# A change to a kernel

A Trainium2 kernel in Tile for eight cores. Each change is traced through the code before it is run; then its result is given, and at the end why.

## The inputs

From the reference program:

~~~python
D_MODEL = 2048
BATCH = 1
SEQ = 256
DEPTH = 2
CHUNK = 64
N_EVEN = (DEPTH + 1) // 2
N_ODD = DEPTH // 2
A_HEADS = 8
A_DK = 128
A_DV = 128
A_WIDTH = A_HEADS * A_DV
B_GROUPS = 8
B_GROUP_DIM = 128
B_WIDTH = B_GROUPS * B_GROUP_DIM
SGU_BLOCK = 128
AB_IN = 4 * A_WIDTH + 2 * B_WIDTH
AB_MIX = A_WIDTH + B_WIDTH
C_HEADS = 32
C_KV_HEADS = 4
C_GROUP = C_HEADS // C_KV_HEADS
HEAD_DIM = 64
WINDOW = 128
WINDOW_CHUNKS = WINDOW // CHUNK
KW = WINDOW_CHUNKS * CHUNK
QKV_DIM = (C_HEADS + 2 * C_KV_HEADS) * HEAD_DIM
ATTN_SCALE = HEAD_DIM ** -0.5
NUM_BUCKETS = 32
MAX_DISTANCE = 128
D_FF = -(-8 * D_MODEL // (3 * 256)) * 256
EPS = 1e-6
kernel_name = "hybrid_hgrn2_sgu_swa_sink_trunk"
_drawn_inputs = setup_float32
def setup_float32(seed: int = 0) -> dict:
    key = jax.random.key(0)
    ks = jax.random.split(key, 17)
    f32 = jnp.float32
    nrm = lambda k, shape, s: jax.random.normal(k, shape, f32) * s
    return {
        "x": nrm(ks[0], (BATCH, SEQ, D_MODEL), 1.0),
        "mix_norm": 1.0 + nrm(ks[1], (DEPTH, D_MODEL), 0.02),
        "ffn_norm": 1.0 + nrm(ks[2], (DEPTH, D_MODEL), 0.02),
        "final_norm": 1.0 + nrm(ks[3], (D_MODEL,), 0.02),
        "w_ab_in": nrm(ks[4], (N_EVEN, D_MODEL, AB_IN), D_MODEL ** -0.5),
        "a_lb_raw": nrm(ks[5], (N_EVEN, A_HEADS * A_DK), 1.0),
        "a_out_norm": 1.0 + nrm(ks[6], (N_EVEN, A_WIDTH), 0.02),
        "b_v_norm": 1.0 + nrm(ks[7], (N_EVEN, B_WIDTH), 0.02),
        "b_spatial_w": nrm(ks[8], (N_EVEN, B_GROUPS, SGU_BLOCK, SGU_BLOCK), SGU_BLOCK ** -0.5),
        "b_spatial_b": 1.0 + nrm(ks[9], (N_EVEN, B_GROUPS, SGU_BLOCK), 0.1),
        "w_ab_out": nrm(ks[10], (N_EVEN, AB_MIX, D_MODEL), AB_MIX ** -0.5),
        "w_qkv": nrm(ks[11], (N_ODD, D_MODEL, QKV_DIM), D_MODEL ** -0.5),
        "c_sinks": nrm(ks[12], (N_ODD, C_HEADS), 0.5),
        "w_c_out": nrm(ks[13], (N_ODD, C_HEADS * HEAD_DIM, D_MODEL), (C_HEADS * HEAD_DIM) ** -0.5),
        "rel_bias": nrm(ks[14], (NUM_BUCKETS, C_HEADS), 0.5),
        "w_ffn_in": nrm(ks[15], (DEPTH, D_MODEL, 2 * D_FF), D_MODEL ** -0.5),
        "w_ffn_out": nrm(ks[16], (DEPTH, D_FF, D_MODEL), D_FF ** -0.5),
    }
def setup_float32(seed=0):
    import zlib
    import numpy as np
    out = dict(_drawn_inputs(seed))
    spreads = {}
    factors = {'mix_norm': 2.891,
     'ffn_norm': 8.621,
     'final_norm': 25.416,
     'a_out_norm': 18.354,
     'b_v_norm': 22.985,
     'c_sinks': 179.03,
     'b_spatial_b': 3.789,
     'rel_bias': 8.0}
    for name, (base, spread) in spreads.items():
        noise = np.random.default_rng([zlib.crc32(name.encode()), seed]).standard_normal(out[name].shape)
        drawn = base * np.exp(spread * noise) if base else spread * noise
        out[name] = __import__('jax').numpy.asarray(drawn.astype(out[name].dtype))
    for name, factor in factors.items():
        out[name] = (out[name] * factor).astype(out[name].dtype)
    return out
def setup_inputs():
    return {k: jnp.asarray(v).astype(jnp.bfloat16) for k, v in setup_float32(0).items()}
~~~

## The kernel

This version passes the check below.

~~~python
import contextlib
import math
import ml_dtypes
import numpy as np
import concourse.bass as bass
import concourse.tile as tile
from concourse import mybir
BF = mybir.dt.bfloat16
F32 = mybir.dt.float32
ALU = mybir.AluOpType
ACTF = mybir.ActivationFunctionType
AX = mybir.AxisListType
DEP_NOSYNC = mybir.DependencyInfo(mybir.DependencyClass.NoSync, mybir.DependencyReason.DATA)
DEP_SYNC = mybir.DependencyInfo(mybir.DependencyClass.Sync, mybir.DependencyReason.DATA)
D = 2048
FF = 704
EPS = 1e-6
NEG = -1e30
LEVELS = [1, 2, 4, 8, 16, 32, 64]
MAX_WEIGHT_DMAS = 3
def input_shard_spec():
    c = ("core_a", "core_b", "hbm")
    return {
        "ffn_norm": (None, c),
        "final_norm": (c,),
        "a_out_norm": (None, c),
        "b_v_norm": (None, c),
        "b_spatial_w": (None, c, None, None),
        "b_spatial_b": (None, c, None),
        "w_ab_out": (None, None, c),
        "c_sinks": (None, c),
        "w_c_out": (None, None, c),
        "rel_bias": (None, c),
        "w_ffn_out": (None, c, None),
    }
def _bucket(rel):
    n = np.abs(rel)
    nf = np.maximum(n, 1).astype(np.float32)
    large = 8 + (np.log(nf / np.float32(8)) / np.float32(math.log(16)) * np.float32(8)).astype(np.int32)
    large = np.minimum(large, 15)
    return np.where(rel > 0, 16, 0) + np.where(n < 8, n, large)
def _tables():
    bf = ml_dtypes.bfloat16
    eye = np.eye(128, dtype=np.float32)
    s = np.arange(128)[:, None]
    t = np.arange(128)[None, :]
    masks = np.zeros((128, 8, 128), np.float32)
    masks[:, 0] = eye
    for i, m in enumerate(LEVELS):
        masks[:, i + 1] = (s // (2 * m) == t // (2 * m)) & (s % (2 * m) < m) & (t % (2 * m) >= m)
    u = np.arange(320)
    onehot = (np.arange(32)[:, None] == _bucket(127 - u)[None, :]).astype(np.float32)
    return masks.reshape(128, 1024).astype(bf), onehot.astype(bf)
SEM = 160
DMA_ISSUE, DMA_START, DMA_DONE = 390, 1100, 900
SEND_START, SEND_DONE = 600, 700
TABLE_LOAD = 1283
class Base:
    def __init__(self, name, make, tag=None, bufs=1, span=None):
        self.name, self.make, self.tag, self.bufs, self.span = name, make, tag, bufs, span
        self.real = None
        self.writers, self.readers = [], []
        self.uses = 0
    def get(self):
        if self.real is None:
            self.real = self.make()
        return self.real
class Lazy:
    def __init__(self, base, steps=()):
        self.base, self.steps = base, steps
    def _add(self, f):
        return Lazy(self.base, self.steps + (f,))
    def __getitem__(self, key):
        return self._add(lambda a: a[key])
    def rearrange(self, *p, **k):
        return self._add(lambda a: a.rearrange(*p, **k))
    def unsqueeze(self, d):
        return self._add(lambda a: a.unsqueeze(d))
    def to_broadcast(self, sh):
        return self._add(lambda a: a.to_broadcast(sh))
    def get(self):
        a = self.base.get()
        for f in self.steps:
            a = f(a)
        return a
def _get(v):
    if isinstance(v, Lazy):
        return v.get()
    return v
class Op:
    __slots__ = ("eng", "fn", "dur", "kind", "size", "table", "preds", "succs", "first", "touch", "prio", "cls", "end", "start", "npred", "tail", "idx")
class Recorder:
    def __init__(self):
        self.ops = []
        self.cls = 0
        self.tiles = []
    def tile(self, name, make, tag=None, bufs=1, span=None):
        b = Base(name, make, tag, bufs, span)
        if span is not None:
            b.under = [o for o in self.tiles if o.span is not None and o.span[0] < span[1] and span[0] < o.span[1]]
        self.tiles.append(b)
        return Lazy(b)
    def add(self, eng, fn, dur, writes, reads, kind="op", size=0, table=None, after=()):
        op = Op()
        op.eng, op.fn, op.dur, op.kind, op.size, op.table = eng, fn, dur, kind, size, table
        op.cls, op.idx = self.cls, len(self.ops)
        op.preds, op.succs = {}, []
        op.first, op.touch = [], []
        def dep(p, data):
            if p is not op:
                op.preds[p.idx] = op.preds.get(p.idx, False) or data
        for p in after:
            dep(p, False)
        wb, rb = [], []
        for v in reads:
            if isinstance(v, Lazy) and v.base not in rb:
                rb.append(v.base)
        for v in writes:
            if isinstance(v, Lazy) and v.base not in wb:
                wb.append(v.base)
        for b in rb:
            for p in b.writers:
                dep(p, True)
        for b in wb:
            if not b.writers and b.span is not None:
                for o in b.under:
                    for p in o.writers + o.readers:
                        dep(p, True)
            if not b.writers and b.tag is not None:
                op.first.append(b)
            if b.readers:
                for p in b.readers:
                    dep(p, True)
                for p in b.writers:
                    dep(p, False)
                b.writers, b.readers = [op], []
            else:
                for p in b.writers:
                    if p.eng == eng:
                        dep(p, False)
                b.writers.append(op)
        for b in rb:
            if b not in wb:
                b.readers.append(op)
        for b in set(rb + wb):
            b.uses += 1
            op.touch.append(b)
        self.ops.append(op)
        return op
    def run(self, warm):
        ops = self.ops
        for op in ops:
            op.npred = len(op.preds)
            for p in op.preds:
                ops[p].succs.append(op)
        for op in reversed(ops):
            lat = op.dur + (4000 if op.kind == "send" else 2000 if op.kind == "dma" else SEM)
            op.tail = lat + max((o.tail for o in op.succs if o.preds[op.idx]), default=0)
            op.prio = op.tail + op.cls * 1000000
        free = {}
        dma_free = 0.0
        table = None
        live = {}
        released = {}
        sp_next = 0
        sp_order = [o for o in ops if o.eng == "SP"]
        ready = [o for o in ops if o.npred == 0]
        n = 0
        order = []
        while ready:
            best = {}
            for o in ready:
                if o.eng == "SP" and o is not sp_order[sp_next]:
                    continue
                t = free.get(o.eng, 0.0)
                for p, data in o.preds.items():
                    q = ops[p]
                    if data:
                        t = max(t, q.end + (SEM if q.eng != o.eng or q.kind != "op" else 40))
                ok = True
                for b in o.first:
                    if live.get(b.tag, 0) >= b.bufs:
                        ok = False
                    else:
                        rel = released.get(b.tag, [])
                        if len(rel) >= b.bufs - live.get(b.tag, 0) and rel:
                            t = max(t, sorted(rel)[-(b.bufs - live.get(b.tag, 0))] + 100)
                if ok:
                    best.setdefault(o.eng, []).append((t, o))
            choice = None
            for e, c in best.items():
                t0 = min(t for t, _ in c)
                t, o = max(((t, o) for t, o in c if t <= t0 + 60), key=lambda v: (v[1].prio, -v[1].idx))
                if choice is None or t < choice[0]:
                    choice = (t, o)
            assert choice is not None, "no operation can run"
            t, o = choice
            ready.remove(o)
            if o.eng == "PE":
                gap = t - free.get("PE", 0.0)
                if gap > 700:
                    warm((gap - 500) * 0.75)
            dur = o.dur
            if o.eng == "ACT" and o.table is not None and o.table != table:
                table = o.table
                dur += TABLE_LOAD
            free[o.eng] = t + dur
            o.start, o.end = t, t + dur
            if o.kind == "dma":
                dma_free = max(t + DMA_START, dma_free) + o.size
                o.end = dma_free + DMA_DONE
            elif o.kind == "send":
                dma_free = max(t + SEND_START, dma_free) + o.size
                o.end = dma_free + SEND_DONE
            if o.eng == "SP":
                sp_next += 1
            for b in o.first:
                live[b.tag] = live.get(b.tag, 0) + 1
            for b in o.touch:
                b.uses -= 1
                if b.uses == 0 and b.tag is not None:
                    live[b.tag] -= 1
                    released.setdefault(b.tag, []).append(o.end)
            o.fn()
            order.append(o)
            for q in o.succs:
                q.npred -= 1
                if q.npred == 0:
                    ready.append(q)
            n += 1
        assert n == len(ops)
class Eng:
    def __init__(self, rec, name, eng, base, per):
        self.rec, self.name, self.eng, self.base, self.per = rec, name, eng, base, per
    def __call__(self, n, speed=1.0, table=None, after=(), dur=None, rw=False):
        me = self
        class Call:
            def __getattr__(self, method):
                def record(*args, **kw):
                    outs = [kw[k] for k in ("out", "accum_out") if k in kw]
                    rest = list(args)
                    if "out" not in kw:
                        outs.append(rest[0])
                        ins = rest[1:]
                    else:
                        ins = rest
                    ins = ins + [v for k, v in kw.items() if k not in ("out", "accum_out")]
                    if rw:
                        ins = ins + outs
                    def fn():
                        getattr(me.eng, method)(*[_get(a) for a in args], **{k: _get(v) for k, v in kw.items()})
                    d = dur if dur is not None else me.base + n * me.per * speed + (93 if "accum_out" in kw else 0)
                    return me.rec.add(me.name, fn, d, outs, ins, table=table, after=after)
                return record
        return Call()
def kernel(tc, ins, outs):
    nc = tc.nc
    out = outs[0]
    masks_np, onehot_np = _tables()
    t_masks = nc.inline_tensor(masks_np, name="t_masks")
    t_onehot = nc.inline_tensor(onehot_np, name="t_onehot")
    pid = nc.sync.partition_id()
    T = nc.tensor
    rec = Recorder()
    with contextlib.ExitStack() as es:
        cpool = es.enter_context(tc.sbuf_pool(name="const", bufs=1))
        rp = es.enter_context(tc.sbuf_pool(name="recv", bufs=1))
        bpool = es.enter_context(tc.sbuf_pool(name="big", bufs=1))
        apool = es.enter_context(tc.sbuf_pool(name="act", bufs=2))
        pp = es.enter_context(tc.psum_pool(name="ps", bufs=7))
        def bank():
            return rec.tile("bank", lambda: pp.tile([128, 512], F32, name="bank", tag="bank", bufs=7), "bank", 7)
        def bank_bf():
            return rec.tile("bank", lambda: pp.tile([128, 1024], BF, name="bank", tag="bank", bufs=7), "bank", 7)
        def const(shape, dt, name):
            return rec.tile(name, lambda: cpool.tile(shape, dt, name=name))
        def big(shape, dt, name, off):
            size = math.prod(shape[1:]) * (4 if dt == F32 else 2)
            return rec.tile(name, lambda: bpool.tile(shape, dt, name=name, offset=off * 1024), span=(off * 1024, off * 1024 + size))
        def act(shape, dt, name, tag=None, bufs=2):
            tag = tag or name
            return rec.tile(name, lambda: apool.tile(shape, dt, name=name, tag=tag, bufs=bufs), tag, bufs)
        dummy_w = cpool.tile([128, 512], BF, name="dummy_w")
        dummy_b = pp.tile([128, 512], F32, name="dummy_b", tag="dummy", bufs=1)
        def warm(ns):
            for _ in range(int(ns // 262)):
                T.matmul(dummy_b[:], dummy_w[:, 0:128], dummy_w[:], start=True, stop=True)
        wq_list, wq_last, sp_ops = [], [None], []
        def wdma(dst, src, size, throttle=True):
            after = []
            if throttle and len(sp_ops) >= MAX_WEIGHT_DMAS:
                after = [sp_ops[-MAX_WEIGHT_DMAS]]
            def fn():
                i = nc.sync.dma_start(out=_get(dst), in_=src)
                if throttle:
                    if len(wq_list) >= MAX_WEIGHT_DMAS:
                        tc.add_manual_dep(i.ins, wq_list[-MAX_WEIGHT_DMAS].ins.name, DEP_SYNC, reason="throttle")
                    wq_list.append(i)
                if wq_last[0] is not None:
                    tc.add_manual_dep(i.ins, wq_last[0].ins.name, DEP_NOSYNC, reason="order")
                wq_last[0] = i
            o = rec.add("SP", fn, DMA_ISSUE, [dst], [], kind="dma", size=size * 1000)
            for p in after:
                o.preds[p.idx] = True
            if throttle:
                sp_ops.append(o)
            return o
        def mm(out_ap, pairs, n, first=True, last=True, check=False, cost=1.0, after=()):
            def fn():
                o = out_ap.get()
                for i, (l, r) in enumerate(pairs):
                    T.matmul(o, _get(l), _get(r), start=(first and i == 0), stop=(last and i == len(pairs) - 1), skip_group_check=check)
            return rec.add("PE", fn, len(pairs) * max(n * 0.52, 27) * cost, [out_ap], [v for p in pairs for v in p], after=after)
        def tr(items, n=128):
            def fn():
                for o, i, e in items:
                    T.transpose(_get(o), _get(i), _get(e))
            return rec.add("PE", fn, len(items) * 68, [o for o, _, _ in items], [v for _, i, e in items for v in (i, e)])
        recv = {}
        for h in (0, 1):
            for nm, shape, dt in ((f"mixg{h}", [128, 8, 256], BF), (f"xg{h}", [128, 8, 256], BF), (f"xss{h}", [128, 8], F32), (f"yss{h}", [128, 8], F32)):
                recv[nm] = rp.tile(shape, dt, name=nm)
        recv["vss"] = rp.tile([128, 16], F32, name="vss")
        recv_l = {}
        for nm, r in recv.items():
            recv_l[nm] = rec.tile(nm, lambda r=r: r)
        with tc.collective(replica_groups=[list(range(8))], sems=25, shared_outs=[r[:] for r in recv.values()]) as cc:
            sem_i = [0]
            def exchange(name, src, alltoall=False):
                key = name.replace("a2a", "mixg").replace("yg", "xg")
                dst = recv[key]
                def fn():
                    sem = cc.sems[sem_i[0]]
                    sem_i[0] += 1
                    if alltoall:
                        inc = cc.remote_dma_broadcast_einops(dst[:], src.get(), remote_sem=sem, rearrange="R p S f -> S p R f")
                    else:
                        d = dst[:].rearrange("p (r f) -> p r f", r=8) if len(dst.shape) == 2 else dst[:]
                        inc = cc.remote_dma_broadcast_einops(d, src.get(), remote_sem=sem, repeat="R p f -> S p R f")
                    cc.wait_inc(sem, inc, acquire=[dst[:]])
                rec.add("POOL", fn, 60, [recv_l[key]], [src], kind="send", size=1460 if dst.shape[-1] == 256 else 25)
                return recv_l[key]
            V = Eng(rec, "DVE", nc.vector, 70, 1.043)
            S = Eng(rec, "ACT", nc.scalar, 70, 0.834)
            G = Eng(rec, "POOL", nc.gpsimd, 100, 2.0)
            nc.vector.memset(dummy_w[:], 0.0)
            _record(rec, nc, ins, out, const, big, act, bank, bank_bf, wdma, mm, tr, exchange, V, S, G, pid, t_masks, t_onehot)
            E = mybir.EngineType
            with tc.manual_schedule(engines={E.PE, E.Activation, E.DVE, E.Pool}):
                rec.run(warm)
def _record(rec, nc, ins, out, const, big, act, bank, bank_bf, wdma, mm, tr, exchange, V, S, G, pid, t_masks, t_onehot):
    def t1k(name):
        return act([128, 256], F32, name, "t1k", 8)
    def t05(name):
        return act([128, 128], F32, name, "t05", 6)
    rec.cls = 9
    x_src = ins["x"][0].rearrange("(t p) d -> t p d", p=128)
    xt = [big([128, D], BF, f"x{t}", 32 + 4 * t) for t in (0, 1)]
    nrA = const([16, 128], BF, "nrA")
    rec.add("ACT", lambda: nc.scalar.dma_start(out=nrA.get(), in_=ins["mix_norm"][0].rearrange("(k p) -> k p", p=128)), 390, [nrA], [], kind="dma", size=25)
    for t in (0, 1):
        wdma(xt[t][:], x_src[t], 1.56, throttle=False)
    wab_src = ins["w_ab_in"][0].rearrange("(k p) (g c) -> g p k c", p=128, g=6)
    wab = {}
    def load_ab(g):
        for kh in (0, 1):
            w = big([128, 8, 128], BF, f"wab{g}{kh}", g * 4 + kh * 2)
            wdma(w[:], wab_src[g][:, kh * 8:kh * 8 + 8, bass.ds(pid * 128, 128)], 1.46)
            for k in range(8):
                wab[g, kh * 8 + k] = w[:, k, :]
    load_ab(1)
    load_ab(0)
    load_ab(5)
    load_ab(2)
    masks = const([128, 1024], BF, "masks")
    wdma(masks[:], t_masks[:], 0.8, False)
    load_ab(3)
    load_ab(4)
    nrB = const([7, 128], BF, "nrB")
    wdma(nrB[0:2, :], ins["ffn_norm"][0].rearrange("(j p) -> j p", p=128), .01, False)
    wdma(nrB[2:4, :], ins["mix_norm"][1].rearrange("(j p) -> j p", p=128)[bass.ds(pid * 2, 2), :], .01, False)
    wdma(nrB[4:6, :], ins["ffn_norm"][1].rearrange("(j p) -> j p", p=128), .01, False)
    wdma(nrB[6:7, :], ins["a_out_norm"][:, :], .01, False)
    swr = const([128, 128], BF, "swr")
    wdma(swr[:], ins["b_spatial_w"][0, 0], .18, False)
    sbr = const([1, 128], BF, "sbr")
    wdma(sbr[:], ins["b_spatial_b"][0], .01, False)
    vnb = const([128, 128], BF, "vnb")
    wdma(vnb[:], ins["b_v_norm"][0:1, :].to_broadcast([128, 128]), .18, False)
    xown = big([128, 2, 256], BF, "xown", 108)
    wdma(xown[:], ins["x"][0].rearrange("(t p) d -> p t d", p=128)[:, :, bass.ds(pid * 256, 256)], .36, False)
    onehot = const([32, 320], BF, "onehot")
    wdma(onehot[:], t_onehot[:], .06, False)
    relb = const([32, 4], BF, "relb")
    wdma(relb[:], ins["rel_bias"][:, :], .01, False)
    wabo_src = ins["w_ab_out"][0].rearrange("(a s p) n -> p a s n", p=128, a=2)
    wabo = []
    for a in (0, 1):
        w = big([128, 8, 256], BF, f"wabo{a}", 24 + 4 * a)
        wdma(w[:], wabo_src[:, a], 1.58)
        wabo.append(w)
    def load_ffn_in(l, off):
        src = ins["w_ffn_in"][l].rearrange("(k p) (u c) -> u p k c", p=128, u=2)
        a, b = {}, {}
        for u in (0, 1):
            for kh in (0, 1):
                w = big([128, 8, 256], BF, f"wfa{l}{u}{kh}", off + u * 8 + kh * 4)
                wdma(w[:], src[u][:, kh * 8:kh * 8 + 8, bass.ds(pid * FF, 256)], 1.58)
                for k in range(8):
                    for j in (0, 1):
                        a[u, kh * 8 + k, j] = w[:, k, j * 128:j * 128 + 128]
        for kh in range(4):
            ks = slice(kh * 4, kh * 4 + 4)
            w = big([128, 4, 896], BF, f"wfb{l}{kh}", off + 16 + kh * 7)
            wdma(w[:, :, 0:448], src[0][:, ks, bass.ds(pid * FF + 256, 448)], 1.39)
            wdma(w[:, :, 512:896], src[1][:, ks, bass.ds(pid * FF + 256, 384)], 1.19)
            wdma(w[:, :, 448:512], src[1][:, ks, bass.ds(pid * FF + 640, 64)], .37)
            for k in range(4):
                for c in range(7):
                    b[kh * 4 + k, c] = w[:, k, c * 128:c * 128 + 128]
        return a, b
    def load_ffn_out(l, off):
        r = []
        src = ins["w_ffn_out"][l]
        for k in range(6):
            w = big([128, D], BF, f"wfo{l}{k}", off + 4 * k)
            n = 128 if k < 5 else 64
            wdma(w[0:n, :], src[k * 128:k * 128 + n, :], 1.58 * n / 128)
            r.append(w)
        return r
    ones_f = const([128, 128], F32, "ones_f")
    ones_b = const([128, 128], BF, "ones_b")
    eye_b = const([128, 128], BF, "eye_b")
    eye_f = const([128, 128], F32, "eye_f")
    mhalf = const([128, 2], F32, "mhalf")
    warm = const([128, 1], F32, "warm")
    G(0, dur=140).memset(ones_b[:], 1.0)
    G(0, dur=300).affine_select(out=eye_b[:], in_=ones_b[:], pattern=[[-1, 128]], compare_op=ALU.is_equal, fill=0.0, base=0, channel_multiplier=1)
    G(0, dur=140).memset(ones_f[:], 1.0)
    G(0, dur=50).memset(mhalf[:], -0.5)
    S(1, table="softplus").activation(warm[:], ones_f[:, 0:1], ACTF.Softplus)
    V(128).tensor_copy(eye_f[:], eye_b[:])
    kz = []
    for i in (0, 1):
        z = const([128, 256], BF, f"kz{i}")
        G(0, dur=250).memset(z[64 - i * 64:128 - i * 64, :], 0.0)
        kz.append(z)
    wm0 = const([128, 16], F32, "wm0")
    def bcast_diag(r):
        dg = t05("rb_d")
        V(128).tensor_scalar(dg[:], eye_f[:], r[:], None, ALU.mult)
        return dg
    def bcast_mm(dg):
        b_ = bank()
        mm(b_[:, 0:128], [(ones_f[:], dg[:])], 128, cost=4)
        return b_
    def rsqrt_col(ss, scale, n=1):
        m = act([128, n], F32, "rc_m", f"rc_m{n}", 4)
        V(n).tensor_scalar(m[:], ss, scale, EPS, ALU.mult, ALU.add)
        r = act([128, n], F32, "rc_r", f"rc_r{n}", 6)
        G(0, dur=520).tensor_tensor(r[:], m[:], mhalf[:, 0:n], ALU.pow)
        return r
    hT = big([128, 2, 16, 128], BF, "hT", 112)
    bc0 = big([128, 2, 128], F32, "bc0", 126)
    rtok = []
    for t in (0, 1):
        tv = []
        for q in (0, 1):
            tb = bank_bf()
            tr([(tb[:, k * 128:k * 128 + 128], xt[t][:, (q * 8 + k) * 128:(q * 8 + k + 1) * 128], eye_b[:]) for k in range(8)])
            tv.append(tb.rearrange("p (k f) -> p k f", k=8))
        if t == 0:
            tb = bank_bf()
            tr([(tb[:, 0:16], nrA[:], eye_b[0:16, 0:16])])
            V(16).tensor_copy(wm0[:], tb[:, 0:16])
        junk = big([128, D], BF, f"junk{t}", 40)
        ss = act([128, 1], F32, "ss")
        S(2048).activation(junk[:], xt[t][:], ACTF.Square, accum_out=ss[:])
        for q in (0, 1):
            if t == 1 and q == 1:
                for k in range(8):
                    S(128, dur=251).activation(hT[:, t, 8 + k, :], tv[q][:, k, :], ACTF.Copy, scale=wm0[:, 8 + k:9 + k])
            else:
                V(1024).tensor_tensor(hT[:, t, q * 8:q * 8 + 8, :], tv[q], wm0[:, q * 8:q * 8 + 8].unsqueeze(2).to_broadcast([128, 8, 128]), ALU.mult)
        r = rsqrt_col(ss[:], 1.0 / D)
        rtok.append(r)
        S(128).copy(bc0[:, t, :], bcast_mm(bcast_diag(r))[:, 0:128])
    bcv = bc0.rearrange("p t f -> p (t f)")
    def proj_feat(g):
        b_ = bank()
        for q in (0, 1):
            mm(b_[:, 0:256].rearrange("p (t f) -> p t f", t=2), [(wab[g, k], hT[:, :, k, :]) for k in range(q * 8, q * 8 + 8)], 256,
               first=q == 0, last=q == 1, check=True)
        return b_
    def proj_tok(g):
        b_ = bank()
        for t in (0, 1):
            mm(b_[:, t * 128:t * 128 + 128], [(hT[:, t, k, :], wab[g, k]) for k in range(16)], 128)
        return b_
    b_ = proj_feat(1)
    pf = big([128, 256], F32, "pf", 132)
    V(256).tensor_tensor(pf[:], b_[:, 0:256], bcv, ALU.mult)
    sp = t1k("sp")
    S(256, table="softplus").activation(sp[:], pf[:], ACTF.Softplus, scale=-1.0)
    Gc = big([128, 256], F32, "Gc", 127)
    V(256, dur=580).tensor_tensor_scan(Gc[:], ones_f[:, 0:1].to_broadcast([128, 256]), sp[:], 0.0, ALU.mult, ALU.subtract)
    b_ = proj_feat(0)
    pq = big([128, 256], F32, "pq", 133)
    V(256).tensor_tensor(pq[:], b_[:, 0:256], bcv, ALU.mult)
    spq = t1k("spq")
    o_sp = S(256, table="softplus").activation(spq[:], pq[:], ACTF.Softplus, scale=-1.0)
    o_e = S(1, table="exp", after=[o_sp]).activation(warm[:], ones_f[:, 0:1], ACTF.Exp)
    LV = [(i, m) for i, m in enumerate(LEVELS + [128])]
    Dh = {}
    Dt = [big([128, 2, 256], F32, f"Dl{i}", 88 + 2 * i) for i in range(4)]
    for i, m in LV:
        E = G if i in (1, 3, 5) else V
        nb = 128 // m
        gv = Gc.rearrange("p (b s m) -> p b s m", s=2, m=m)
        dv = Dt[i // 2][:, i % 2, :].rearrange("p (b s m) -> p b s m", s=2, m=m)
        mid = gv[:, :, 0, m - 1:m].to_broadcast([128, nb, m])
        E(128).tensor_tensor(dv[:, :, 1, :], gv[:, :, 1, :], mid, ALU.subtract)
        E(128).tensor_tensor(dv[:, :, 0, :], mid, gv[:, :, 0, :], ALU.subtract)
    kd = t1k("kd")
    V(256).tensor_tensor(kd[:], sp[:], pf[:], ALU.add)
    kb = act([128, 256], BF, "kb", bufs=1)
    S(256, table="exp", after=[o_e]).activation(kb[:], kd[:], ACTF.Exp, scale=-1.0)
    eq = t1k("eq")
    o_q = S(256, table="exp", after=[o_e]).activation(eq[:], spq[:], ACTF.Exp, scale=-1.0)
    qb = act([128, 256], BF, "qb", bufs=1)
    V(256).tensor_tensor(qb[:], eq[:], pq[:], ALU.mult)
    El = [big([128, 2, 256], BF, f"El{i}", 96 + i) for i in range(4)]
    Xl = [big([128, 2, 256], BF, f"Xl{i}", 100 + i) for i in range(4)]
    o_x = [o_q]
    for c in range(4):
        o_x.append(S(512, table="exp", after=[o_e]).activation(El[c][:], Dt[c][:], ACTF.Exp))
    for i, m in LV:
        ev = El[i // 2][:, i % 2, :].rearrange("p (b s m) -> p b s m", s=2, m=m)
        xv = Xl[i // 2][:, i % 2, :].rearrange("p (b s m) -> p b s m", s=2, m=m)
        E = G if i in (3, 5) else V
        for side, src in ((0, kb), (1, qb)):
            sv = src.rearrange("p (b s m) -> p b s m", s=2, m=m)
            E(128, speed=.5 if E is V else 1).tensor_tensor(xv[:, :, side, :], ev[:, :, side, :], sv[:, :, side, :], ALU.mult)
    o_g = S(1, table="gelu", after=o_x).activation(warm[:], ones_f[:, 0:1], ACTF.Gelu)
    pv = proj_tok(5)
    gv_ = big([128, 2, 128], F32, "gv_", 128)
    vss = act([128, 2], F32, "vss_", bufs=1)
    for t in (0, 1):
        S(128, dur=251, table="gelu", after=[o_g]).activation(gv_[:, t, :], pv[:, t * 128:t * 128 + 128], ACTF.Gelu, scale=rtok[t][:])
    for t in (0, 1):
        jk = t05("jk")
        S(128).activation(jk[:], gv_[:, t, :], ACTF.Square, accum_out=vss[:, t:t + 1])
    vg = exchange("vss", vss[:])
    pi = proj_tok(2)
    vtok = act([128, 2, 128], BF, "vtok", bufs=1)
    for t in (0, 1):
        S(128, dur=251).activation(vtok[:, t, :], pi[:, t * 128:t * 128 + 128], ACTF.Copy, scale=rtok[t][:])
    att = [[big([128, 4, 128], BF, f"att{t}{q}", 104 + 2 * t + q) for q in (0, 1)] for t in (0, 1)]
    for q in (0, 1):
        for t in (0, 1):
            sl = slice(t * 128, t * 128 + 128)
            b_ = bank()
            for i in range(4):
                lv = q * 4 + i
                if lv == 0:
                    l_, r_ = kb[:, sl], qb[:, sl]
                else:
                    l_ = r_ = Xl[(lv - 1) // 2][:, (lv - 1) % 2, sl]
                mm(b_[:, i * 128:i * 128 + 128], [(l_, r_)], 128)
            V(512).tensor_tensor(att[t][q][:], b_.rearrange("p (l f) -> p l f", l=4),
                                 masks[:, q * 512:q * 512 + 512].rearrange("p (l f) -> p l f", l=4), ALU.mult)
    b_ = bank()
    mm(b_[:, 0:128], [(Xl[3][:, 1, 0:128], Xl[3][:, 1, 128:256])], 128)
    attx = act([128, 128], BF, "attx", bufs=1)
    S(128).copy(attx[:], b_[:, 0:128])
    swT = const([128, 128], BF, "swT")
    tb = bank_bf()
    tr([(tb[:, 0:128], swr[:], eye_b[:])])
    V(128).tensor_copy(swT[:], tb[:, 0:128])
    G(0, dur=100, rw=True).memset(swT[64:128, 0:64], 0.0)
    tb = bank_bf()
    tr([(tb[:, 0:7], nrB[:], eye_b[0:7, 0:7])])
    nrm = const([128, 7], F32, "nrm")
    V(7).tensor_copy(nrm[:], tb[:, 0:7])
    xo = []
    tb = bank_bf()
    tr([(tb[:, (t * 2 + j) * 128:(t * 2 + j + 1) * 128], xown[:, t, j * 128:j * 128 + 128], eye_b[:]) for t in (0, 1) for j in (0, 1)])
    for t in (0, 1):
        xx = act([128, 2, 128], F32, f"xo{t}")
        V(256).tensor_copy(xx[:], tb[:, t * 256:t * 256 + 256].rearrange("p (j f) -> p j f", j=2))
        xo.append(xx)
    pg = proj_tok(3)
    gr = big([128, 2, 128], F32, "gr", 130)
    for t in (0, 1):
        V(128).tensor_scalar(gr[:, t, :], pg[:, t * 128:t * 128 + 128], rtok[t][:], None, ALU.mult)
    th = t1k("th")
    S(256, table="gelu", after=[o_g]).activation(th[:], gr.rearrange("p t f -> p (t f)"), ACTF.Tanh, scale=0.5)
    gw = big([128, 256], F32, "gw", 131)
    V(256, speed=.5).tensor_scalar(th[:], th[:], 0.5, 0.5, ALU.mult, ALU.add)
    V(256).tensor_tensor(gw[:], th[:], gr.rearrange("p t f -> p (t f)"), ALU.mult)
    b_ = proj_feat(4)
    pu = big([128, 256], F32, "pu", 109)
    V(256).tensor_tensor(pu[:], b_[:, 0:256], bcv, ALU.mult)
    ug = big([128, 256], F32, "ug", 129)
    o_u = S(256, table="gelu", after=[o_g]).activation(ug[:], pu[:], ACTF.Gelu)
    S(1, table="exp", after=[o_u]).activation(warm[:], ones_f[:, 0:1], ACTF.Exp)
    vs2 = act([128, 2], F32, "vs2", bufs=1)
    V(16).tensor_reduce(vs2[:], vg.rearrange("p (r t) -> p t r", r=8), AX.X, ALU.add)
    vr = rsqrt_col(vs2[:], 1.0 / 1024, n=2)
    mixg = []
    for t in (0, 1):
        rec.cls = 9 - t
        mx = act([128, 2, 128], BF, "mx")
        b_ = bank()
        pairs = [(att[t][l // 4][:, l % 4, :], vtok[:, t, :]) for l in range(8)]
        if t == 1:
            pairs.append((attx[:], vtok[:, 0, :]))
        mm(b_[:, 0:128], pairs, 128)
        jk = t05("jk")
        os_ = act([128, 1], F32, "os_")
        S(128).activation(jk[:], b_[:, 0:128], ACTF.Square, accum_out=os_[:])
        ro = rsqrt_col(os_[:], 1.0 / 128)
        og = act([128, 128], BF, "og")
        V(128).scalar_tensor_tensor(og[:], b_[:, 0:128], ro[:], gw[:, t * 128:t * 128 + 128], ALU.mult, ALU.mult)
        tb = bank_bf()
        tr([(tb[:, 0:128], og[:], eye_b[:])])
        S(128, dur=251).activation(mx[:, 0, :], tb[:, 0:128], ACTF.Copy, scale=nrm[:, 6:7])
        vn = act([128, 128], BF, "vn")
        V(128).scalar_tensor_tensor(vn[:], gv_[:, t, :], vr[:, t:t + 1], vnb[:], ALU.mult, ALU.mult)
        b_ = bank()
        mm(b_[:, 0:128], [(ones_b[0:1, :], sbr[:]), (vn[:], swT[:])], 128)
        V(128).tensor_tensor(mx[:, 1, :], b_[:, 0:128], ug[:, t * 128:t * 128 + 128], ALU.mult)
        mixg.append(exchange(f"mixg{t}", mx.rearrange("p a f -> p (a f)")))
    rec.cls = 2
    bias1 = const([128, 4, 192], BF, "bias1")
    bias0 = const([128, 4, 128], BF, "bias0")
    for i in (0, 1):
        b_ = bank()
        for g in range(4):
            items = [(b_[:, 0:384].rearrange("p (h k) -> p h k", h=4)[:, :, o], onehot[:, 191 - i * 96 - o:319 - i * 96 - o]) for o in range(g * 24, g * 24 + 24)]
            def fn(items=items):
                for o, l in items:
                    nc.tensor.matmul(o.get(), l.get(), relb[:].get(), start=True, stop=True)
            rec.add("PE", fn, 24 * 27, [b_], [onehot, relb])
        V(384).tensor_copy(bias1[:, :, i * 96:i * 96 + 96], b_[:, 0:384].rearrange("p (h k) -> p h k", h=4))
    V(512, speed=.3).tensor_copy(bias0[:], bias1[:, :, 64:192])
    G(0, dur=250, rw=True).memset(bias0[0:64, :, 64:128], NEG)
    G(0, dur=250, rw=True).memset(bias1[0:64, :, 128:192], NEG)
    G(0, dur=250, rw=True).memset(bias1[64:128, :, 0:64], NEG)
    def residual_send(ps, t, wcol, name, ssname):
        xn = act([128, 2, 128], F32, f"xo{t}")
        V(256).tensor_tensor(xn[:], ps, xo[t][:], ALU.add)
        xw = act([128, 2, 128], BF, "xw")
        for j in (0, 1):
            V(128).tensor_scalar(xw[:, j, :], xn[:, j, :], nrm[:, wcol + j:wcol + j + 1], None, ALU.mult)
        xo[t] = xn
        g = exchange(name, xw.rearrange("p j f -> p (j f)"))
        sq = act([128, 2, 128], BF, "sqx")
        S(256).activation(sq[:], xn[:], ACTF.Square)
        b_ = bank()
        mm(b_[:, 0:1], [(sq[:, j, :], ones_b[:, 0:1]) for j in (0, 1)], 1)
        ssp = act([128, 1], F32, "ssp")
        S(1).copy(ssp[:], b_[:, 0:1])
        sg = exchange(ssname, ssp[:])
        return g, sg
    def out_proj(gath, w, t, wcol):
        b_ = bank()
        for j in (0, 1):
            mm(b_[:, j * 128:j * 128 + 128], [(w(s_, a, j), gath[:, s_, a * 128:a * 128 + 128]) for s_ in range(8) for a in (0, 1)], 128)
        return residual_send(b_[:, 0:256].rearrange("p (j f) -> p j f", j=2), t, wcol, f"xg{t}", f"xss{t}")
    def rstd_bc(sg):
        s_ = act([128, 1], F32, "rb_s")
        V(8).tensor_reduce(s_[:], sg[:], AX.X, ALU.add)
        r = rsqrt_col(s_[:], 1.0 / D)
        b_ = bcast_mm(bcast_diag(r))
        bc = act([128, 128], F32, "rb_b", bufs=4)
        S(128).copy(bc[:], b_[:, 0:128])
        return r, bc
    def kp(k):
        return 64 if k == 5 else 128
    def ffn(xs, wa, wb, wo, t, token_major):
        g, sg = xs
        chain_cls = rec.cls
        xk = [g[:, k // 2, (k % 2) * 128:(k % 2) * 128 + 128] for k in range(16)]
        hid = act([128, 6, 128], BF, "act")
        r, bc = rstd_bc(sg)
        def fused(b_, n, kt, parts=128, upart=0, goff=0, uoff=None):
            rec.cls = chain_cls
            w_ = n * 128
            def v3(a):
                return a.rearrange("p (n f) -> p n f", n=n)
            gs, th, us = t1k("gs"), t1k("th"), t1k("us")
            bcb = bc[0:parts].unsqueeze(1).to_broadcast([parts, n, 128])
            V(w_).tensor_tensor(v3(gs[0:parts, 0:w_]), v3(b_[0:parts, goff:goff + w_]), bcb, ALU.mult)
            S(w_, table="exp").activation(th[0:parts, 0:w_], gs[0:parts, 0:w_], ACTF.Tanh, scale=0.5)
            bcu = bc[upart:upart + parts].unsqueeze(1).to_broadcast([parts, n, 128])
            V(w_).scalar_tensor_tensor(v3(us[0:parts, 0:w_]), v3(b_[upart:upart + parts, uoff:uoff + w_]), 0.5, bcu, ALU.mult, ALU.mult)
            V(w_).scalar_tensor_tensor(gs[0:parts, 0:w_], th[0:parts, 0:w_], 1.0, gs[0:parts, 0:w_], ALU.add, ALU.mult)
            V(w_).tensor_tensor(hid[0:parts, kt:kt + n, :].rearrange("p n f -> p (n f)"), gs[0:parts, 0:w_], us[0:parts, 0:w_], ALU.mult)
            rec.cls = chain_cls - 4
        rec.cls = chain_cls - 4
        for bi in (0, 1):
            b_ = bank()
            for u in (0, 1):
                for j in (0, 1):
                    mm(b_[:, (u * 2 + j) * 128:(u * 2 + j + 1) * 128],
                       [((wa[u, k, j] if bi == 0 else wb[k, u * 4 + j]), xk[k]) for k in range(16)], 128)
            fused(b_, 2, bi * 2, goff=0, uoff=256)
        b_ = bank()
        for u in (0, 1):
            mm(b_[:, u * 128:u * 128 + 128], [(wb[k, u * 4 + 2], xk[k]) for k in range(16)], 128)
        fused(b_, 1, 4, goff=0, uoff=128)
        b_ = bank()
        mm(b_[:, 0:128], [(wb[k, 3], xk[k]) for k in range(16)], 128)
        fused(b_, 1, 5, parts=64, upart=64, goff=0, uoff=0)
        send = act([128, 8, 256], BF, "send", bufs=2)
        for q in range(4):
            b_ = bank()
            if token_major:
                mm(b_[:], [(hid[0:kp(k), k, :], wo[k][0:kp(k), q * 512:q * 512 + 512]) for k in range(6)], 512)
            else:
                for i in range(4):
                    m = q * 4 + i
                    mm(b_[:, i * 128:i * 128 + 128], [(wo[k][0:kp(k), m * 128:m * 128 + 128], hid[0:kp(k), k, :]) for k in range(6)], 128)
            dst = send[:, q * 2:q * 2 + 2, :].rearrange("p s f -> p (s f)")
            rec.cls = chain_cls
            if q % 2 == 0:
                S(512).copy(dst, b_[:])
            else:
                V(512).tensor_copy(dst, b_[:])
            rec.cls = chain_cls - 4
        rec.cls = chain_cls
        return exchange(f"a2a{t}", send[:], alltoall=True)
    rec.cls = 5
    fa0 = load_ffn_in(0, 44)
    fo0 = load_ffn_out(0, 88)
    sinkb = const([128, 4], BF, "sinkb")
    wdma(sinkb[:], ins["c_sinks"][0:1, :].to_broadcast([128, 4]), .06, False)
    finb = const([128, 256], BF, "finb")
    wdma(finb[:], ins["final_norm"][:].unsqueeze(0).to_broadcast([128, 256]), .2, False)
    qkv_src = ins["w_qkv"][0].rearrange("(k p) c -> p k c", p=128)
    wq = []
    for kh in (0, 1):
        w = big([128, 8, 256], BF, f"wq{kh}", 112 + 4 * kh)
        wdma(w[:], qkv_src[:, kh * 8:kh * 8 + 8, bass.ds(pid * 256, 256)], 1.58)
        wq.append(w)
    kvo = (pid // 2) * 64
    wk = big([128, 16, 2, 64], BF, "wk", 120)
    wdma(wk[:, :, 0, :], qkv_src[:, :, bass.ds(kvo + 2048, 64)], 1.46)
    wv = big([128, 16, 64], BF, "wv", 124)
    wdma(wv[:], qkv_src[:, :, bass.ds(kvo + 2304, 64)], 1.46)
    V(1024, speed=.3).tensor_copy(wk[:, :, 1, :], wk[:, :, 0, :])
    wco_src = ins["w_c_out"][0].rearrange("(k p) n -> p k n", p=128)
    wco = []
    for kh in (0, 1):
        w = big([128, 8, 256], BF, f"wco{kh}", 126 + 4 * kh)
        wdma(w[:], wco_src[:, kh * 8:kh * 8 + 8, :], 1.58)
        wco.append(w)
    def stage0(t):
        rec.cls = 9 - t
        return out_proj(mixg[t], lambda s_, a, j: wabo[a][:, s_, j * 128:j * 128 + 128], t, 0)
    xg = [stage0(t) for t in (0, 1)]
    a2a = []
    for t in (0, 1):
        rec.cls = 9 - t
        a2a.append(ffn(xg[t], *fa0, fo0, t, False))
    vtk = []
    def attention(yg, t):
        g, sg = yg
        xk = [g[:, k // 2, (k % 2) * 128:(k % 2) * 128 + 128] for k in range(16)]
        r, bc = rstd_bc(sg)
        bk = bank()
        mm(bk[:, 0:128], [(wk[:, k].rearrange("p a c -> p (a c)"), xk[k]) for k in range(16)], 128)
        bq = bank()
        for j in (0, 1):
            mm(bq[:, j * 128:j * 128 + 128], [(wq[k // 8][:, k % 8, j * 128:j * 128 + 128], xk[k]) for k in range(16)], 128)
        bv = bank()
        mm(bv[:, 0:64], [(xk[k], wv[:, k, :]) for k in range(16)], 64)
        for i in (0, 1):
            p_ = slice(i * 64, i * 64 + 64)
            V(128).tensor_tensor(kz[i][p_, t * 128:t * 128 + 128], bk[p_, 0:128], bc[p_, :], ALU.mult)
        qT = act([128, 2, 128], BF, "qT")
        V(256).scalar_tensor_tensor(qT[:], bq[:, 0:256].rearrange("p (j f) -> p j f", j=2), 0.125,
                                    bc[:].unsqueeze(1).to_broadcast([128, 2, 128]), ALU.mult, ALU.mult)
        vt = act([128, 64], BF, f"vt{t}", bufs=1)
        S(64, dur=200).activation(vt[:], bv[:, 0:64], ACTF.Copy, scale=r[:])
        vtk.append(vt)
        nk = 128 if t == 0 else 192
        bias = bias0 if t == 0 else bias1
        P = act([128, 4, 256], BF, "P", "t2k", 4)
        if t == 1:
            G(0, dur=250).memset(P[:, :, 0:64], 0.0)
        pv0 = 0 if t == 0 else 64
        mx4 = act([128, 4], F32, "mx4")
        lb = []
        for pr in (0, 1):
            b_ = bank()
            lv = b_[:, 0:2 * nk].rearrange("p (h k) -> p h k", h=2)
            mm(b_[:, 0:2 * nk], [(eye_b[:], bias[:, pr * 2:pr * 2 + 2, :].rearrange("p h k -> p (h k)"))], 2 * nk, last=False, check=True)
            for i in (0, 1):
                mm(lv[:, i, :], [(qT[:, pr, :], kz[i][:, t * 64:t * 64 + nk])], nk, first=False, check=True)
            V(2 * nk).tensor_reduce(mx4[:, pr * 2:pr * 2 + 2], lv, AX.X, ALU.max)
            lb.append(lv)
        nm = act([128, 4], F32, "nm")
        V(4).tensor_tensor(nm[:], mx4[:], sinkb[:], ALU.max)
        ng = act([128, 4], F32, "ng")
        V(4).tensor_scalar(ng[:], nm[:], -1.0, None, ALU.mult)
        sm = act([128, 4], F32, "sm")
        V(4).tensor_tensor(sm[:], sinkb[:], nm[:], ALU.subtract)
        den = act([128, 4], F32, "den")
        S(4, table="exp").activation(sm[:], sm[:], ACTF.Exp)
        for h in range(4):
            S(nk + 60, table="exp").activation(P[:, h, pv0:pv0 + nk], lb[h // 2][:, h % 2, :], ACTF.Exp, bias=ng[:, h:h + 1], accum_out=den[:, h:h + 1])
        V(4).tensor_tensor(den[:], den[:], sm[:], ALU.add)
        V(4).reciprocal(den[:], den[:])
        V(4 * nk).tensor_tensor(P[:, :, pv0:pv0 + nk], P[:, :, pv0:pv0 + nk], den[:].unsqueeze(2).to_broadcast([128, 4, nk]), ALU.mult)
        nt = 1 if t == 0 else 2
        tb = bank_bf()
        tr([(tb[:, (h * nt + i) * 128:(h * nt + i + 1) * 128], P[:, h, i * 128:i * 128 + 128], eye_b[:]) for h in range(4) for i in range(nt)])
        PT = act([128, 1024], BF, "PT", "t2k", 4)
        n_ = nt * 512
        S(n_ // 2).copy(PT[:, 0:n_ // 2], tb[:, 0:n_ // 2])
        V(n_ // 2).tensor_copy(PT[:, n_ // 2:n_], tb[:, n_ // 2:n_])
        ob = bank()
        for h in range(4):
            p_ = slice((h % 2) * 64, (h % 2) * 64 + 64)
            mm(ob[p_, (h // 2) * 128:(h // 2) * 128 + 128],
               [((vtk[i] if t == 1 else vtk[0])[:], PT[:, (h * nt + i) * 128:(h * nt + i + 1) * 128]) for i in range(nt)], 128, check=True)
        mx = act([128, 2, 128], BF, "mx")
        S(256).copy(mx.rearrange("p a f -> p (a f)"), ob[:, 0:256])
        return exchange(f"mixg{t}", mx.rearrange("p a f -> p (a f)"))
    fa1 = load_ffn_in(1, 0)
    x1 = []
    for t in (0, 1):
        rec.cls = 9 - t
        b_ = bank()
        mm(b_[:, 0:256], [(eye_b[:], a2a[t][:, r, :]) for r in range(8)], 256)
        yg = residual_send(b_[:, 0:256].rearrange("p (j f) -> p j f", j=2), t, 2, f"yg{t}", f"yss{t}")
        m_ = attention(yg, t)
        x1.append(out_proj(m_, lambda s_, a, j: wco[s_ // 4][:, (s_ % 4) * 2 + a, j * 128:j * 128 + 128], t, 4))
    fo1 = load_ffn_out(1, 44)
    for t in (0, 1):
        rec.cls = 9 - t
        a2 = ffn(x1[t], *fa1, fo1, t, True)
        b_ = bank()
        mm(b_[:, 0:256], [(eye_b[:], a2[:, r, :]) for r in range(8)], 256, last=False, check=True)
        for j in (0, 1):
            mm(b_[:, j * 128:j * 128 + 128], [(xo[t][:, j, :], eye_f[:])], 128, first=False, check=True, cost=4)
        z = act([128, 256], BF, "z")
        V(256).tensor_tensor(z[:], b_[:, 0:256], finb[:], ALU.mult)
        zg = exchange(f"yg{t}", z[:])
        jk = t1k("jk2")
        ssp = act([128, 1], F32, "ssp")
        S(256).activation(jk[:], b_[:, 0:256], ACTF.Square, accum_out=ssp[:])
        sg = exchange(f"yss{t}", ssp[:])
        s_ = act([128, 1], F32, "rb_s")
        V(8).tensor_reduce(s_[:], sg[:], AX.X, ALU.add)
        r = rsqrt_col(s_[:], 1.0 / D)
        o = big([128, D], BF, f"o{t}", 68 + 4 * t)
        V(2048, speed=.27).tensor_scalar(o[:], zg.rearrange("p s f -> p (s f)"), r[:], None, ALU.mult)
        rec.add("SP", lambda t=t, o=o: nc.sync.dma_start(out=out[0, t * 128:t * 128 + 128, :], in_=o.get()), DMA_ISSUE, [], [o], kind="dma", size=1580)
~~~

## The check

Each version is built for the chip and then run in the instruction-level simulator with its race detector on. The run must end, and the outputs must be finite and agree with the reference within bounds. A version can fail by a data race, a semaphore race, a deadlock, NaN or inf, wrong values, a read of memory that it has not written, or a refusal by the build. The simulator fills memory that was never written with NaN and refuses most reads of bytes that still belong to an earlier tile. Tile gives a tile its slot at its first write; tiles of one tag take their slots in the order in which the code first writes them, while other ready work may be reordered; a deadlock over slots is found when the kernel is built.

## Change 1, to the kernel above

~~~diff
--- before.py
+++ after.py
@@ -122,7 +122,7 @@
             for p in b.writers:
                 dep(p, True)
         for b in wb:
-            if not b.writers and b.span is not None:
+            if not b.readers and b.span is not None:
                 for o in b.under:
                     for p in o.writers + o.readers:
                         dep(p, True)
@@ -426,6 +426,8 @@
             w = big([128, D], BF, f"wfo{l}{k}", off + 4 * k)
             n = 128 if k < 5 else 64
             wdma(w[0:n, :], src[k * 128:k * 128 + n, :], 1.58 * n / 128)
+            if n < 128:
+                V(2048, speed=.3).memset(w[n:128, :], 0.0)
             r.append(w)
         return r
     ones_f = const([128, 128], F32, "ones_f")
@@ -676,13 +678,12 @@
         bc = act([128, 128], F32, "rb_b", bufs=4)
         S(128).copy(bc[:], b_[:, 0:128])
         return r, bc
-    def kp(k):
-        return 64 if k == 5 else 128
     def ffn(xs, wa, wb, wo, t, token_major):
         g, sg = xs
         chain_cls = rec.cls
         xk = [g[:, k // 2, (k % 2) * 128:(k % 2) * 128 + 128] for k in range(16)]
         hid = act([128, 6, 128], BF, "act")
+        V(128).memset(hid[64:128, 5, :], 0.0)
         r, bc = rstd_bc(sg)
         def fused(b_, n, kt, parts=128, upart=0, goff=0, uoff=None):
             rec.cls = chain_cls
@@ -717,11 +718,11 @@
         for q in range(4):
             b_ = bank()
             if token_major:
-                mm(b_[:], [(hid[0:kp(k), k, :], wo[k][0:kp(k), q * 512:q * 512 + 512]) for k in range(6)], 512)
+                mm(b_[:], [(hid[:, k, :], wo[k][:, q * 512:q * 512 + 512]) for k in range(6)], 512)
             else:
                 for i in range(4):
                     m = q * 4 + i
-                    mm(b_[:, i * 128:i * 128 + 128], [(wo[k][0:kp(k), m * 128:m * 128 + 128], hid[0:kp(k), k, :]) for k in range(6)], 128)
+                    mm(b_[:, i * 128:i * 128 + 128], [(wo[k][:, m * 128:m * 128 + 128], hid[:, k, :]) for k in range(6)], 128)
             dst = send[:, q * 2:q * 2 + 2, :].rearrange("p s f -> p (s f)")
             rec.cls = chain_cls
             if q % 2 == 0:
~~~

### Trace

1. The hunks in order.
 - `Recorder.add`: the test that adds edges to `b.under` changes from `not b.writers` to `not b.readers`.
 - `load_ffn_out`: for k=5 (n=64), a DVE memset of `w[64:128, :]`, a `big` tile at offset off+20 KiB.
 - `ffn`: `kp` goes, and a DVE memset of `hid[64:128, 5, :]` (tag "act", bufs 2) is added.
 - Output matmuls: k=5 now contracts over 128 rows, in both the token-major and the other form.

2. Edge rule. Can the wider test build a cycle? Every edge runs from an operation already recorded, so it points to a lower index, and SP order is record order too. For a first write both lists are empty, so the old edges remain. The second and third `wfb` DMAs, which are later writes before any read, gain edges that SP order already implied. No cycle arises.

3. `wfo05`, off=88: bytes 108 to 112 KiB. Earlier tiles there are `xown` (108 to 109) and `pu` (109 to 110). `hT` begins at 112 and `att11` ends at 108. The memset is the second recorded writer: the DMA is in `b.writers`, and `p.eng == eng` is false for SP against DVE, so the two are unordered. They touch rows 0 to 63 and 64 to 127, which are disjoint. Could the memset be emitted first, over live `pu`? `b.readers` is empty, so it receives edges from the `xown` transpose and the `pu` Gelu. Under the old test it would have had none.

4. `wfo15`, off=44: bytes 64 to 68 KiB, over `wfb00` (60 to 67) and `wfb01` (67 to 74). `load_ffn_out(1, 44)` is recorded after both layer-0 `ffn` calls, so the readers list holds both token tiles' matmuls and the memset follows them. Outputs `o0`, `o1` start at 68 and do not touch it.

5. Who writes the rows now read? `wo[5]`: DMA rows 0 to 63, memset rows 64 to 127. `hid[:, 5, :]`: `fused(..., 5, parts=64)` rows 0 to 63, memset the rest. The matmul's read loop takes data edges from every entry of `b.writers`, so both writers precede it. Zero times zero adds nothing to the sum, and no NaN-filled row is read. The Trainium skill's SBUF page lets VectorE write SBUF; starting at partition 64 matches the existing `kz[0]` slice.

6. Slots of tag "act". The `hid` memset reads nothing, so all four are ready at the start, with two slots. Does the priority choose a bad pair? `rec.cls` is 9 for t=0 and 8 for t=1, worth 1,000,000 each. Layer-0 t0 goes first, then layer-1 t0 (also class 9), ahead of layer-0 t1. So one slot is held from early on for layer 1, and layer-0 t1 must await the last output matmul of layer-0 t0.

7. Can that wait close a loop? Layer-0 t0 needs its weights, `t1k` slots and banks, and nothing from layer-0 t1. Meanwhile t1's last multiply in each `fused` is blocked, retaining `gs`, `th` and `us`. With 8 `t1k` slots, two blocked calls hold 6 and a third fills the tag. Would t0 still need one? The later projections of both tiles wait on the same `wb` DMAs; t0's matmuls have class 5 against 4 and its vector work 9 against 8. While `wb` is absent t1 can finish only its first `fused`, 3 slots, leaving 5 for t0, whose calls need 3 at a time. A t1 bank of four 16-matmul groups costs over 4 µs, so t0's calls are through before t1 fills the tag.

8. Output stage of t0: it needs banks, not `t1k`. Blocked t1 retains at most its ungated banks, fewer than 7. Layer-0 t0 ends, its slot frees, and of the two class-8 memsets layer-0 t1 has the longer tail and takes it. Layer-1 t1 follows when layer-0 t1 or layer-1 t0 is released. Emission follows this order and tiles are created lazily in `get()`, so slot order agrees. Whether Tile reuses whichever slot is free is its own work; the language description gives allocation from a free pool.

9. Write order in `hid`: memset and `fused` are on DVE, get a non-data edge, and cover different rows for column 5; no value passes between them. Tile sizes are unchanged, so no space grows. The last k still carries `stop`.

10. Forecast. The riskiest access is the `wfo` memset over recycled bytes, closed by the `not b.readers` edge; next is early slot taking by `hid`, closed by priorities that let layer-0 t0 finish alone. Nothing found leads to a failure, so a pass is expected, with slot pressure the residual doubt.

Verdict before the run: it passes the check (chance of passing: 82 in 100).

### Result

The version passed the check.

## Why change 1 passed

A near version deadlocked:

~~~text
concourse.bass_interp.DeadlockException: Deadlock detected!
Tile xown_532 (needed by I-533, InstDMACopy from kernel.py::294) is waiting for a slot of tag 'offset=110592 bytes=1024 bufs=1 align_bytes=32' of pool 'big' (bufs=1); live tiles on the bytes of that tag's free slots: wfo05_162.
Tile pu_603 (needed by I-604, InstTensorTensor from kernel.py::251) is waiting for a slot of tag 'offset=111616 bytes=1024 bufs=1 align_bytes=32' of pool 'big' (bufs=1); live tiles on the bytes of that tag's free slots: wfo05_162.
If tiles on the same bytes must be live at the same time, give one of them other bytes, for example with offset= or a larger ring window.
[cut]
~~~

From that version to this one:

~~~diff
--- before.py
+++ after.py
@@ -123,5 +123,5 @@
                 dep(p, True)
         for b in wb:
-            if not b.writers and b.span is not None:
+            if not b.readers and b.span is not None:
                 for o in b.under:
                     for p in o.writers + o.readers:
~~~

It could most easily have broken at the new `V(2048, speed=.3).memset(w[n:128, :], 0.0)`. `wfo05` spans 108 to 112 KiB, over `xown` (from 108) and `pu` (from 109).

The DMA is recorded first and gets edges from every earlier user of those bytes. The memset is the second writer. Against the DMA, `p.eng == eng` is false (SP and DVE), so the DMA's edges do not hold it back. Only the loop over `b.under` can. Under `if not b.readers` that loop runs for it, because the tile has no reader yet, so it waits for the users of `xown` and `pu`.

The near version has `if not b.writers`. The memset then had no predecessor, could be emitted early and became the tile's first write. The message fits: offsets 110592 and 111616 are 108 and 109 KiB, and `xown_532` and `pu_603` wait while `wfo05_162` is live. `wfo05` is freed only after its matmuls, which depend on values from `xown` and `pu`.

The deciding rule, that a slot is taken at the first write, is the stated Tile behaviour; the message gives the two waits on `wfo05`, and the code gives the other half of the cycle, that its matmuls need `xown` and `pu`. In the kernel before the change, the DMA was the only writer of `wfo05`, so the old test sufficed. Tile finds this deadlock at build, so no program reaches a chip.

The trace in hindsight. Step 3 decided it: it asked whether the memset could be emitted first over live `pu`, closed this with `not b.readers`, and said that under the old test the memset "would have had none"; the near version's deadlock bears that out. Step 7 is false in its slot count: `th` is last read by the `scalar_tensor_tensor` that rewrites `gs`, which is not blocked, so a blocked call retains only `gs` and `us`. Two blocked calls hold 4 slots, not 6, a third makes 6 and does not fill the tag, and one blocked call leaves 6 for t0, not 5. The miscount overstates the pressure, so its conclusion is not harmed. Steps 7 and 8 rest partly on estimates: the order of t0 and t1 comes from the recorder's cost model, and slot reuse was left to Tile. The pass settles the open doubt about `hid` slots for this build and simulator run; a run on a chip is not run.

To carry over. When a change gives a tile on recycled bytes a second writer on another engine, check that this writer also carries the edges to the earlier users of those bytes, since whichever writer is emitted first takes the slot.
